# A change to a kernel

A Trainium2 kernel in raw Bass. Each change is traced through the code before it is run; then its result is given, and at the end why.

## The inputs

From the reference program:

~~~python
D_MODEL = 1024
BATCH = 1
SEQ = 512
DEPTH = 2
D_FF = ((8 * D_MODEL // 3 + 127) // 128) * 128
D_CONV = D_MODEL
CONV_WIDTH = 31
CONV_GROUPS = 8
D_RNN = ((4 * D_MODEL // 3 + 127) // 128) * 128
RNN_BLOCKS = 16
RNN_BLOCK = D_RNN // RNN_BLOCKS
RNN_CONV_WIDTH = 4
RG_LRU_C = 8.0
LN_EPS = 1e-5
D_IN = 2 * D_CONV + 2 * D_RNN + 2 * D_MODEL
SPLITS = [D_CONV, 2 * D_CONV, 2 * D_CONV + D_RNN, 2 * D_CONV + 2 * D_RNN, 2 * D_CONV + 2 * D_RNN + D_MODEL]
DEEPNORM_ALPHA = (2 * DEPTH) ** 0.25
DEEPNORM_BETA = (8 * DEPTH) ** -0.25
kernel_name = "hybrid_conformer_conv_rglru_deepnorm"
~~~

The reference program's inputs, by name, type and shape:

~~~text
x: float32 [1, 512, 1024]
ffn1_w_gu: float32 [2, 1024, 5632]
ffn1_w_down: float32 [2, 2816, 1024]
ln1_g: float32 [2, 1024]
ln1_b: float32 [2, 1024]
mix_w_in: float32 [2, 1024, 6912]
mix_b_in: float32 [2, 6912]
conv_dw_w: float32 [2, 31, 1024]
conv_dw_b: float32 [2, 1024]
conv_gn_g: float32 [2, 1024]
conv_gn_b: float32 [2, 1024]
conv_w_proj: float32 [2, 1024, 1024]
rnn_conv_w: float32 [2, 4, 1408]
rnn_conv_b: float32 [2, 1408]
rnn_w_a: float32 [2, 16, 88, 88]
rnn_b_a: float32 [2, 1408]
rnn_w_x: float32 [2, 16, 88, 88]
rnn_b_x: float32 [2, 1408]
rnn_lambda: float32 [2, 1408]
rnn_w_proj: float32 [2, 1408, 1024]
mix_w_out: float32 [2, 1024, 1024]
ln2_g: float32 [2, 1024]
ln2_b: float32 [2, 1024]
ffn2_w_gu: float32 [2, 1024, 5632]
ffn2_w_down: float32 [2, 2816, 1024]
ln3_g: float32 [2, 1024]
ln3_b: float32 [2, 1024]
~~~

## The kernel

This version passes the check below. Parts that the changes do not touch are left out, as marked.

~~~python
import math
import concourse.bass as bass
from concourse import mybir
F32 = mybir.dt.float32
F32R = mybir.dt.float32r
ALU = mybir.AluOpType
ACT = mybir.ActivationFunctionType
P = 128
RING = 4
AHEAD = 3
EPS = 1e-5
L, S, D = 2, 512, 1024
DFF, DRNN = 2816, 1408
TAPS, RTAPS = 31, 4
KD, KF, KR = D // P, DFF // P, DRNN // P
NB = S // P
RB = DRNN // 16
ALPHA = (2 * L) ** 0.25
UW = 1024
FFN_UNITS = 2 * KF + KF
U_FFN = (0, 0)
MIX = FFN_UNITS
U_C, U_RG = MIX, MIX + 2 * KD
U_R = U_RG + KR
G_EARLY = 3
U_G = U_R + 3 * KR + G_EARLY
U_YR = U_G + 2 * KD - G_EARLY
U_YC = U_YR + 2 * KD
U_O = U_YC + KD
U_FFN = (0, U_O + KD)
UPL = U_FFN[1] + FFN_UNITS
assert UPL % RING == 0
HALVES = (slice(0, S // 2), slice(S // 2, S))
N_LAM = 17
R_GROUPS = [[("rx", 0), ("rx", 1), ("rx", 2)]]
for _p in range(0, KR, 2):
    R_GROUPS.append([])
    for _j in (_p, _p + 1):
        if _j < KR:
            R_GROUPS[-1] += [("rx", _j + 3) if _j + 3 < KR else ("g", _j + 3 - KR), ("bda", _j), ("bdx", _j)]
R_UNITS = [u for g in R_GROUPS for u in g]
assert len(R_UNITS) == U_G - U_R
YR_ORDER = [8, 9, 10, 0, 1, 2, 3, 4, 5, 6, 7]
YR_SPLIT = [(0, 6), (6, KR)]
HG_SLOT = {8: 0, 9: 2, 10: 3}
C_SLOT = {0: 1, 1: 0, 2: 3}
VTAPS = TAPS - 2
TAPS_BY = {U_C - 1: 0}
for _i in range(2 * KD):
    TAPS_BY[U_C + _i] = max(0, 72 * (_i - 2) // (2 * KD - 3))
for _i in range(KR):
    TAPS_BY[U_RG + _i] = 72 + 59 * (_i + 1) // KR
for _i in range(U_G - U_R + 1):
    TAPS_BY[U_R + _i] = min(131 + 2 * (_i + 1), 137 + 8 * (max(_i, 2) - 2) // 6, 5 * VTAPS)
for _i in range(U_YR - U_G):
    TAPS_BY[U_G + _i] = 5 * VTAPS + (0, 4, 8, 12, 16, 20, 24, 29, 34, 40, 46, 52, 54)[_i]
for _i in range(2 * KD):
    TAPS_BY[U_YR + _i] = min(TAPS_BY[U_YR - 1] + 3 * _i, KD * VTAPS)
INIT_AT = {U_C + 3: 0, U_G + 1: 5}
for _rel in range(U_C, U_YR + 2 * KD):
    for _c in (1, 2, 3, 4, 6, 7):
        if TAPS_BY[_rel - 1] < _c * VTAPS <= TAPS_BY[_rel]:
            INIT_AT[_rel] = _c
assert len(INIT_AT) == KD and TAPS_BY[U_YR + 2 * KD - 1] == KD * VTAPS
PC = {}
_n = 0
for _name, _w in (("b_c", 2 * KD), ("b_rg", KR), ("b_rx", KR), ("b_g", 2 * KD), ("cw", KD * TAPS), ("cb", KD),
                  ("gg", KD), ("gb", KD), ("rw", KR * RTAPS), ("rb", KR), ("ba", KR), ("bx", KR), ("lam", KR)):
    PC[_name] = _n
    _n += _w
NPAR = _n
SQ_UP = 2.0 ** 60
def adv(q, s, d):
    return q + (s + d) // RING, (s + d) % RING
def trunk(nc, wst, xtok, par, lnp, out):
    sb, at = nc.alloc_sbuf_tensor, nc.alloc_sbuf_tensor_at
# ... lines 77 to 79 left out
    x_hi = sb("x_hi", [P, KD, S], F32R)
    x_lo = sb("x_lo", [P, KD, S], F32R)
    res = sb("res", [P, NB, D], F32)
    a_hi = sb("a_hi", [P, RING, S], F32R)
    a_lo = sb("a_lo", [P, RING, S], F32R)
# ... lines 85 to 93 left out
    A0 = nc.sbuf_base - 23040 * 4
    gates = at("gates", [P, 2 * KD, S], F32, offset=A0)
    hgm = at("hgm", [P, KR, S], F32, offset=A0 + 32768)
    cpad = at("cpad", [P, KD, TAPS - 1 + S], F32, offset=A0 + 55296)
    ct = at("ct", [P, 6, S], F32, offset=A0 + 72640)
    rxp = at("rxp", [P, 2, RTAPS - 1 + S], F32, offset=A0 + 84928)
    tx = at("tx", [P, 1, S], F32, offset=A0 + 89056)
    h = at("h", [P, KF, S], F32, offset=A0)
    sg = at("sg", [P, 1, S], F32, offset=A0 + 45056)
    yb = at("yb", [P, 2, D], F32, offset=A0 + 47104)
    gb = at("gb", [P, 2, D], F32, offset=A0 + 55296)
    sq = at("sq", [P, D], F32, offset=A0 + 63488)
    yg = at("yg", [P, D], F32, offset=A0 + 67584)
    gsq, grs = ct[:, 2], ct[:, 3]
    sgc = tx[:, 0]
    rcf = [gates[:, 11], gates[:, 12], gates[:, 13], gates[:, 14], hgm[:, 8]]
    accs = [(hgm[:, 9], hgm[:, 10]), (hgm[:, 7], hgm[:, 8]), (hgm[:, 9], hgm[:, 10]), (hgm[:, 7], hgm[:, 8]),
            (hgm[:, 9], hgm[:, 10]), (ct[:, 4], ct[:, 5]), (ct[:, 0], ct[:, 1]), (ct[:, 4], ct[:, 5])]
    RT = [[gates[:, 15], tx[:, 0], ct[:, 0], ct[:, 1]], [ct[:, 2], ct[:, 3], ct[:, 4], ct[:, 5]]]
    bank = [nc.alloc_psum_tensor(f"bank{i}", [P, S], F32) for i in range(8)]
    sem = nc.alloc_semaphore
    raw_landed = [sem(f"raw_landed{i}") for i in range(RING)]
    res_landed = [sem(f"res_landed{b}") for b in range(NB)]
    par_landed, gb_landed = sem("par_landed"), sem("gb_landed")
    out_written = sem("out_written")
    consts, eps_ready = sem("consts"), sem("eps_ready")
    settled = sem("settled")
# ... lines 121 to 133 left out
    rchi_ready, rclo_ready = sem("rchi_ready"), sem("rclo_ready")
    ra_done, rs_done, rv_done, ru_done, hg_done = (sem(x) for x in ("ra_done", "rs_done", "rv_done", "ru_done", "hg_done"))
    gate_done = sem("gate_done")
    cs_hi, cs_lo, hs_hi, hs_lo = (sem(x) for x in ("cs_hi", "cs_lo", "hs_hi", "hs_lo"))
    mr_done, mc_done, m_done = sem("mr_done"), sem("mc_done"), sem("m_done")
    C_HMUL, C_CMUL, C_GELU, C_RX, C_RA, C_GATE, C_M, C_MR, C_Y = 2, 2, 4, 2, 2, 4, 2, 2, NB
    def U(q, s):
        return q * RING + s
    def q0(l, rel):
        return l * (UPL // RING) + rel // RING, rel % RING
    def one(t, i):
        return t[:, bass.ds(i, 1)].rearrange("p a n -> p (a n)")
    def col(name, l, i):
        return pr[:, bass.ds(l * NPAR + (i + PC[name]), 1)]
    def conv_out(g):
        return cpad[:, bass.ds(g, 1), TAPS - 1:].rearrange("p a n -> p (a n)")
    def hg_pair(j):
        return (x_hi[:, j], x_lo[:, j]) if j < KD else (a_hi[:, HG_SLOT[j]], a_lo[:, HG_SLOT[j]])
    def c_pair(j):
        return (a_hi[:, C_SLOT[j]], a_lo[:, C_SLOT[j]]) if j in C_SLOT else (x_hi[:, j], x_lo[:, j])
    def unit_cols(rel):
        if U_R <= rel < U_G:
            return 3 * P if R_UNITS[rel - U_R][0] in ("bda", "bdx") else UW
        if U_YR <= rel < U_YC:
            k0, k1 = YR_SPLIT[(rel - U_YR) % 2]
            return (k1 - k0) * P
        return UW
    def r_done(l, kind, j):
        return l * UPL + (U_R + R_UNITS.index((kind, j)) + RING + 1)
    def done(l, rel):
        return l * UPL + (rel + RING + 1)
    def g_rel(i):
        return U_R + R_UNITS.index(("g", i)) if i < G_EARLY else U_G + i - G_EARLY
    def g_bank(i):
        return bank[6 + i % 2] if i in (2, 3) else bank[(4, 5, 1, 3)[i % 4]]
    def f32(ap):
        return ap.bitcast(F32)
    def settle(eng):
        eng.sem_inc(settled, 1)
    with nc.Block() as block:
        @block.sync
        def _(sp):
            def load(q, s, cols=UW):
                sp.wait_ge(lo_ready, U(q, s) + 1)
                sp.dma_start(w_raw[:, s, 0:cols],
                             wst[bass.ds(U(q, s), 1), :, 0:cols].rearrange("u p n -> (u p) n")
                             ).then_inc(raw_landed[s], 16)
            def loads(q, s, n):
                with sp.Fori(0, n // RING) as it:
                    for i in range(RING):
                        load(*adv(q + it, s, i))
                for i in range(n // RING * RING, n):
                    load(*adv(q, s, i))
# ... lines 187 to 237 left out
        def _(act):
# ... lines 239 to 245 left out
            def split(q, s, cols=UW):
                act.wait_ge(raw_landed[s], q * 16 + 16)
                act.wait_ge(unit_done, U(q, s) + 1)
                act.activation(w_hi[:, s, 0:cols], w_raw[:, s, 0:cols], ACT.Copy).then_inc(hi_ready, 1)
            def asplit(q, s, src, k, n):
                act.wait_ge(unit_done, U(q, s) + 1)
                act.activation(a_hi[:, s], one(src, k), ACT.Copy).then_inc(ahi_ready, 1)
            def xt(l, n, b):
                for i in range(2):
                    act.wait_ge(xpose_done, l * 24 + (KD + 8 * n + 2 * b + i + 1))
                    act.activation(x_hi[:, 4 * i:4 * i + 4, b * P:(b + 1) * P],
                                   bank[2 * b + i][:].rearrange("p (k n) -> p k n", k=4), ACT.Copy
                                   ).then_inc(xhi_ready, 1)
            def ln_square(l, n, b):
                X, st = l * 12 + (4 * n + b), lns[:, b % 2]
                act.wait_ge(ln_chain, X * 4 + 3)
                if b:
                    act.wait_ge(lnsq_done, X)
                act.activation(sq[:], yb[:, b % 2], ACT.Square, bias=st[:, 2:3], accum_out=st[:, 3:4]
                               ).then_inc(lnsq_done, 1)
            def tail(l, n, q, s):
                ln_square(l, n, 0)
                ln_square(l, n, 1)
                xt(l, n, 0)
                ln_square(l, n, 2)
                xt(l, n, 1)
                split(*adv(q, s, 0))
                split(*adv(q, s, 1))
                ln_square(l, n, 3)
            def resume(l, n, q, s):
                split(*adv(q, s, 2))
                xt(l, n, 2)
                xt(l, n, 3)
            def ffn(l, f):
                q, s = q0(l, U_FFN[f])
                def pair(q, s, t, down):
                    T = l * (2 * KF) + (f * KF + t)
                    for i in range(2):
                        split(*adv(q, s, AHEAD + i))
                        if down[i] is not None:
                            asplit(*adv(q, s, AHEAD + i), h, down[i], None)
                    act.wait_ge(unit_done, U(q, s) + (RING + 1))
                    act.wait_ge(hmul_done, T + C_HMUL)
                    act.activation(sg[:, 0], bank[down[2]][:], ACT.Silu).then_inc(silu_done, 1)
# ... lines 290 to 308 left out
                if f == 0:
                    resume(l, 0, *adv(qd, sd, KF))
            def gn_square(l, g):
                act.wait_ge(xc_done, l * KD + g + 1)
                act.activation(gsq, conv_out(g), ACT.Square).then_inc(sq_done, 1)
            def gn_rstd(l, g):
                act.wait_ge(var_done, l * KD + g + 1)
                act.activation(grs, bank[7][:], ACT.Ln, bias=epsb[:]).then_inc(gln_done, 1)
                act.wait_ge(gln_done, l * KD + g + 1)
                act.activation(grs, grs, ACT.Exp, scale=-0.5).then_inc(grs_done, 1)
            def gn_silu(l, g):
                act.wait_ge(gy_done, l * KD + g + 1)
                act.activation(conv_out(g), conv_out(g), ACT.Silu, bias=col("gb", l, g), scale=col("gg", l, g)
                               ).then_inc(gn_done, 1)
            def hg_hi(l, j):
                act.activation(hg_pair(j)[0], hgm[:, j], ACT.Copy).then_inc(hs_hi, 1)
            def c_hi(l, j):
                act.wait_ge(gn_done, l * KD + j + 1)
                act.activation(c_pair(j)[0], conv_out(j), ACT.Copy).then_inc(cs_hi, 1)
            act.wait_ge(eps_ready, 1)
            xt(0, -1, 0)
            for s in range(AHEAD - 1):
                act.wait_ge(raw_landed[s], 16)
                act.activation(w_hi[:, s], w_raw[:, s], ACT.Copy).then_inc(hi_ready, 1)
                if s == 0:
                    xt(0, -1, 1)
            with act.Fori(0, L) as l:
                resume(l, -1, *q0(l, 0))
                ffn(l, 0)
                def ahead(rel):
                    split(*q0(l, rel + AHEAD), unit_cols(rel + AHEAD))
                def conv_init(rel):
                    if rel not in INIT_AT:
                        return
                    c = INIT_AT[rel]
                    act.wait_ge(cmul_done, l * KD + (c + 1 + C_CMUL))
                    if c == 0:
                        act.wait_ge(pads_ready, l * 2 + 1)
                    elif c in (5, 6):
                        act.wait_ge(hg_done, l * KR + (c + 5))
                    elif c >= 2:
                        act.wait_ge(conv_done, l * KD + (c - 1))
                    act.activation(accs[c][0], cpad[:, c, 0:S], ACT.Identity, bias=col("cb", l, c),
                                   scale=col("cw", l, c * TAPS)).then_inc(init_done, 1)
                    act.activation(accs[c][1], cpad[:, c, 1:1 + S], ACT.Copy, scale=col("cw", l, c * TAPS + 1)
                                   ).then_inc(init_done, 1)
                def c_gate(j):
                    act.wait_ge(unit_done, done(l, U_C + 2 * j + 1))
                    act.wait_ge(cmul_done, l * KD + (j + C_CMUL))
                    act.activation(sgc, bank[2 * (j % 2) + 1][:], ACT.Sigmoid,
                                   bias=col("b_c", l, j * 2 + 1)).then_inc(csig_done, 1)
                for i in range(2 * KD):
                    ahead(U_C + i)
                    conv_init(U_C + i)
                    if i % 2 == 0 and i:
                        c_gate(i // 2 - 1)
                def rg_gelu(j):
                    act.wait_ge(unit_done, done(l, U_RG + j))
                    act.activation(gates[:, j], bank[j % 4][:], ACT.Gelu_apprx_tanh,
                                   bias=col("b_rg", l, j)).then_inc(gelu_done, 1)
                def norm_steps(i, g):
                    if i % 4 == 2:
                        gn_square(l, g)
                    if i % 4 == 3:
                        gn_rstd(l, g)
                for i in range(KR):
# ... lines 375 to 380 left out
                    if i in (4, 8):
                        gn_silu(l, i // 4 - 1)
                    norm_steps(i, i // 4)
                def rx_evac(j):
                    act.wait_ge(unit_done, r_done(l, "rx", j))
                    act.wait_ge(pads_ready, l * 2 + 2)
                    if j >= 2:
                        act.wait_ge(rc_done, l * KR + (j - 1))
                    act.activation(rxp[:, j % 2, RTAPS - 1:], bank[4 + j % 2][:], ACT.Identity,
                                   bias=col("b_rx", l, j)).then_inc(rx_done, 1)
                def rc_hi(j):
                    act.wait_ge(rc_done, l * KR + (j + 1))
                    if j >= 4:
                        act.wait_ge(unit_done, r_done(l, "bdx", j - 3))
                    act.activation(a_hi[:, j % 4], rcf[j % 5], ACT.Copy).then_inc(rchi_ready, 1)
                def r_sigmoids(js):
                    for j in js:
                        r, i, a, v = RT[j % 2]
                        act.wait_ge(unit_done, r_done(l, "bdx", j))
                        if j >= 2:
                            act.wait_ge(hg_done, l * KR + (j - 1))
                        act.activation(r, bank[j % 2][:], ACT.Sigmoid, bias=col("ba", l, j)).then_inc(ra_done, 1)
                        act.activation(i, bank[2 + j % 2][:], ACT.Sigmoid, bias=col("bx", l, j)).then_inc(ra_done, 1)
                def r_exps(js, between=None):
                    n = l * (KR * 5) + (5 * js[0] + 2 * len(js) + C_RA * 5)
                    act.wait_ge(ra_done, n)
                    for m, j in enumerate(js):
                        r, i, a, v = RT[j % 2]
                        act.activation(a, r, ACT.Exp, scale=sp8[:, 1, bass.ds(l * KR + j, 1)]).then_inc(ra_done, 1)
                        act.wait_ge(ra_done, n + (3 * m + 1))
                        act.activation(v, a, ACT.Square).then_inc(ra_done, 1)
                        act.activation(r, r, ACT.Tanh, scale=sp8[:, 0, bass.ds(l * KR + j, 1)]).then_inc(ra_done, 1)
                        if m == 0 and between is not None:
                            rc_hi(between)
                def r_sqrts(js):
                    for j in js:
                        v = RT[j % 2][3]
                        act.wait_ge(rv_done, l * (KR * 2) + (2 * (js[-1] + 1) if j == js[0] else 2 * (j + 1)))
                        act.activation(v, v, ACT.Sqrt, scale=SQ_UP).then_inc(rs_done, 1)
                def gate(i):
                    act.wait_ge(unit_done, done(l, g_rel(i)))
                    act.wait_ge(hg_done, l * KR + min(i + 1, KR))
                    act.activation(gates[:, i], g_bank(i)[:], ACT.Sigmoid, bias=col("b_g", l, i)
                                   ).then_inc(gate_done, 1)
                rel = U_R
# ... lines 426 to 477 left out
                for i in range(G_EARLY, 2 * KD):
                    ahead(g_rel(i))
                    conv_init(g_rel(i))
                    if i == 3:
                        r_sigmoids(last)
                    else:
                        gate(i - 1)
                    if i == 4:
                        r_exps(last)
                    if i == 5:
                        r_sqrts(last)
                    if i == 12:
                        gn_silu(l, 3)
                    if i >= 8:
                        norm_steps(i, i // 4 + 1)
                    if i == 12:
                        for j in HG_SLOT:
                            hg_hi(l, j)
                act.wait_ge(unit_done, done(l, U_YR - 1))
                for j in range(KD):
                    hg_hi(l, j)
                for i in range(2 * KD):
                    ahead(U_YR + i)
                    conv_init(U_YR + i)
                    if i == 0:
                        gate(2 * KD - 1)
                    if i % 4 == 0:
                        if i != 4:
                            gn_silu(l, i // 4 + (4 if i == 0 else 3))
                    if i == 13:
                        c_hi(l, 0)
                    if i == 15:
                        c_hi(l, 1)
                        c_hi(l, 2)
                    if i >= 4:
                        norm_steps(i, i // 4 + 4)
                act.wait_ge(unit_done, done(l, U_YC - 1))
                for j in range(3, KD - 1):
                    c_hi(l, j)
                gn_silu(l, KD - 1)
                c_hi(l, KD - 1)
                for i in range(KD):
                    ahead(U_YC + i)
                def o_tile(k):
                    act.wait_ge(m_done, l * KD + (k + 1 + C_M))
                    act.wait_ge(unit_done, done(l, U_O + (max(k - RING, -1) if k else -RING)))
                    act.activation(a_hi[:, q0(l, U_O + k)[1]], hgm[:, k], ACT.Copy).then_inc(ahi_ready, 1)
                for k in range(AHEAD):
                    o_tile(k)
                for k in range(AHEAD, KD):
                    split(*q0(l, U_O + k))
                    o_tile(k)
                tail(l, 1, *q0(l, U_O + KD))
                resume(l, 1, *q0(l, U_O + KD))
                ffn(l, 1)
        @block.vector
        def _(dve):
# ... lines 535 to 539 left out
            def split(q, s, cols=UW):
                dve.wait_ge(hi_ready, U(q, s) + 1)
                dve.tensor_tensor(w_lo[:, s, 0:cols], w_raw[:, s, 0:cols], f32(w_hi[:, s, 0:cols]),
                                  ALU.subtract).then_inc(lo_ready, 1)
            def asplit(s, src, k, n):
                dve.wait_ge(ahi_ready, n + 1)
                dve.tensor_tensor(a_lo[:, s], one(src, k), f32(a_hi[:, s]), ALU.subtract).then_inc(alo_ready, 1)
            def ln_sums(l, n, b):
                X = l * 12 + (4 * n + b)
# ... lines 549 to 563 left out
            def ln_gain(l, n, b):
                X = l * 12 + (4 * n + b)
                y, st = yb[:, b % 2], lns[:, b % 2]
                dve.wait_ge(ln_chain, X * 4 + 3)
                if b == 0:
                    dve.wait_ge(gb_landed, l * 48 + (16 * n + 16))
                else:
                    dve.wait_ge(y_ready, X + C_Y)
                dve.scalar_tensor_tensor(yg[:], y, st[:, 2:3], gb[:, 0], ALU.add, ALU.mult).then_inc(ln_chain, 1)
            def ln_out(l, n, b):
                X = l * 12 + (4 * n + b)
                dve.wait_ge(ln_chain, X * 4 + 4)
                dve.wait_ge(rstd_ready, X + 1)
                dve.scalar_tensor_tensor(res[:, b], yg[:], lns[:, b % 2, 5:6], gb[:, 1], ALU.mult, ALU.add
                                         ).then_inc(y_ready, 1)
            def xt(l, n, b):
                for i in range(2):
                    dve.wait_ge(xhi_ready, l * 24 + (KD + 8 * n + 2 * b + i + 1))
                    at = (slice(None), slice(4 * i, 4 * i + 4), slice(b * P, (b + 1) * P))
                    dve.tensor_tensor(x_lo[at], bank[2 * b + i][:].rearrange("p (k n) -> p k n", k=4),
                                      f32(x_hi[at]), ALU.subtract).then_inc(xlo_ready, 1)
            def tail(l, n, q, s):
                for b in range(2):
# ... lines 587 to 599 left out
            def resume(l, n, q, s):
                split(*adv(q, s, 2))
                xt(l, n, 2)
                xt(l, n, 3)
# ... lines 604 to 607 left out
                def link(ins):
                    steps[0] += 1
                    ins.then_inc(lam_dve, 1)
                    dve.wait_ge(lam_dve, l * N_LAM + steps[0])
# ... lines 612 to 628 left out
            def ffn(l, f):
                q, s = q0(l, U_FFN[f])
                N0 = l * (2 * KF + KD) + f * (KF + KD)
                def pair(q, s, t, down, bk):
                    T = l * (2 * KF) + (f * KF + t)
                    for i in range(2):
                        split(*adv(q, s, AHEAD + i))
                        if down[i] is not None:
                            asplit(adv(q, s, AHEAD + i)[1], h, down[i], N0 + down[i])
                    dve.wait_ge(silu_done, T + 1)
                    dve.wait_ge(unit_done, U(*adv(q, s, 1)) + (RING + 1))
                    dve.tensor_tensor(one(h, t), bank[bk + 1][:], sg[:, 0], ALU.mult).then_inc(hmul_done, 1)
                with dve.Fori(0, KF // 2 - 1) as it:
                    pair(*adv(q + it, s, 0), it * 2, (None, None), 0)
# ... lines 643 to 661 left out
            def taps(l, rel):
                for n in range(TAPS_BY[rel - 1], TAPS_BY[rel]):
                    c, k = n // VTAPS, n % VTAPS + 2
                    T = l * (KD * VTAPS) + n
                    acc = accs[c][k % 2]
                    if k < 4:
                        dve.wait_ge(init_done, l * (2 * KD) + (2 * c + k - 1))
                    else:
                        dve.wait_ge(tap_done, T - 1)
                    dve.scalar_tensor_tensor(acc, cpad[:, c, k:k + S], col("cw", l, c * TAPS + k), acc,
                                             ALU.mult, ALU.add).then_inc(tap_done, 1)
                    if k == TAPS - 1:
                        dve.wait_ge(tap_done, T + 1)
                        dve.tensor_tensor(conv_out(c), *accs[c], ALU.add).then_inc(conv_done, 1)
            def gn_center(l, g):
                dve.wait_ge(mean_done, l * KD + g + 1)
                dve.tensor_tensor(conv_out(g), conv_out(g), bank[6][:], ALU.subtract).then_inc(xc_done, 1)
            def gn_scale(l, g):
                dve.wait_ge(grs_done, l * KD + g + 1)
                dve.tensor_tensor(conv_out(g), conv_out(g), grs, ALU.mult).then_inc(gy_done, 1)
            dve.memset(epsb[:], EPS).then_inc(eps_ready, 1)
            xt(0, -1, 0)
# ... lines 684 to 687 left out
            with dve.Fori(0, L) as l:
# ... lines 689 to 694 left out
                def ahead(rel):
                    split(*q0(l, rel + AHEAD), unit_cols(rel + AHEAD))
                def c_gated(j):
                    dve.wait_ge(csig_done, l * KD + (j + 1))
                    dve.scalar_tensor_tensor(conv_out(j), bank[2 * (j % 2)][:], col("b_c", l, 2 * j), sgc,
                                             ALU.add, ALU.mult).then_inc(cmul_done, 1)
                for i in range(2 * KD):
                    ahead(U_C + i)
                    if i % 2 == 0 and i:
                        c_gated(i // 2 - 1)
                    taps(l, U_C + i)
                def norm_steps(i, g):
                    if i % 4 == 1:
                        gn_center(l, g)
                    if i % 4 == 3:
                        gn_scale(l, g)
# ... lines 711 to 719 left out
                def rconv(j):
                    n = l * (KR * 3) + 3 * j
                    dve.wait_ge(rx_done, l * KR + (j + 1 + C_RX))
                    if j >= 5:
                        dve.wait_ge(rclo_ready, l * KR + (j - 4))
                        dve.wait_ge(rv_done, l * (KR * 2) + (2 * ((j - 5) // 2 * 2) + (j - 5) % 2 + 1))
                    w = lambda k: col("rw", l, RTAPS * j + k)
                    src = lambda k: rxp[:, j % 2, k:k + S]
                    dst = rcf[j % 5]
                    dve.tensor_scalar(dst, src(0), w(0), col("rb", l, j), ALU.mult, ALU.add).then_inc(rtap_done, 1)
                    for k in range(1, RTAPS):
                        dve.wait_ge(rtap_done, n + k)
                        dve.scalar_tensor_tensor(dst, src(k), w(k), dst, ALU.mult, ALU.add
                                                 ).then_inc(rtap_done if k < RTAPS - 1 else rc_done, 1)
                def rc_lo(j):
                    dve.wait_ge(rchi_ready, l * KR + (j + 1))
                    dve.tensor_tensor(a_lo[:, j % 4], rcf[j % 5], f32(a_hi[:, j % 4]), ALU.subtract
                                      ).then_inc(rclo_ready, 1)
                def r_inputs(js):
                    for j in js:
                        r, i, a, v = RT[j % 2]
                        dve.wait_ge(ra_done, l * (KR * 5) + (5 * js[0] + 2 * (j - js[0]) + 2 + C_RA * 5))
                        dve.tensor_tensor(i, i, rcf[j % 5], ALU.mult).then_inc(rv_done, 1)
                def r_squares(js):
                    for m, j in enumerate(js):
                        r, i, a, v = RT[j % 2]
                        dve.wait_ge(ra_done, l * (KR * 5) + (5 * js[0] + 2 * len(js) + 3 * (m + 1) + C_RA * 5))
                        dve.scalar_tensor_tensor(v, v, 1.0, r, ALU.add, ALU.mult).then_inc(rv_done, 1)
                def r_scans(js):
                    n = l * (KR * 2) + 2 * js[0]
                    for j in js:
                        r, i, a, v = RT[j % 2]
                        dve.wait_ge(rs_done, l * KR + (j + 1))
                        dve.scalar_tensor_tensor(v, v, SQ_UP ** -0.5, i, ALU.mult, ALU.mult).then_inc(ru_done, 1)
                    for m, j in enumerate(js):
                        r, i, a, v = RT[j % 2]
                        dve.wait_ge(ru_done, n + (m + 1))
                        dve.tensor_tensor_scan(r, a, v, 0.0, ALU.mult, ALU.add).then_inc(ru_done, 1)
                    for m, j in enumerate(js):
                        r = RT[j % 2][0]
                        dve.wait_ge(ru_done, n + (len(js) + m + 1))
                        dve.wait_ge(gelu_done, l * KR + (j + 1 + C_GELU))
                        dve.tensor_tensor(hgm[:, j], r, gates[:, j], ALU.mult).then_inc(hg_done, 1)
                rel = U_R
                for i in range(3):
                    ahead(rel + i)
                    if i:
                        rconv(i - 1)
                    if i == 1:
                        gn_scale(l, 2)
                    if i == 2:
                        rc_lo(0)
                    taps(l, rel + i)
                rel += 3
                for p in range(0, KR - 1, 2):
                    old = [p - 2, p - 1] if p else []
                    for i in range(6):
                        ahead(rel + i)
                        if i == 0 and p == 0:
                            rc_lo(1)
                        if i == 0:
                            rconv(p + 2)
                            r_inputs(old)
                        if i == 1:
                            rc_lo(p + 2)
                            if p + 3 < KR:
                                rconv(p + 3)
                        if i == 2 and old:
                            r_squares(old)
                        if i == 3:
                            if p + 3 < KR:
                                rc_lo(p + 3)
                            if old:
                                r_scans(old)
                        taps(l, rel + i)
                    rel += 6
                old, last = [KR - 3, KR - 2], [KR - 1]
                for i in range(3):
                    ahead(rel + i)
                    (r_inputs, r_squares, r_scans)[i](old)
                def hg_lo(j, n):
                    dve.wait_ge(hs_hi, l * KR + (n + 1))
                    dve.tensor_tensor(hg_pair(j)[1], hgm[:, j], f32(hg_pair(j)[0]), ALU.subtract).then_inc(hs_lo, 1)
                def c_lo(j):
                    dve.wait_ge(cs_hi, l * KD + (j + 1))
                    dve.tensor_tensor(c_pair(j)[1], conv_out(j), f32(c_pair(j)[0]), ALU.subtract).then_inc(cs_lo, 1)
                for i in range(G_EARLY, 2 * KD):
                    ahead(g_rel(i))
                    if i < 6:
                        (r_inputs, r_squares, r_scans)[i - 3](last)
                    if i > 8 and i % 4 == 1:
                        norm_steps(i, i // 4 + 1)
                    if i == 12:
                        for m, j in enumerate(HG_SLOT):
                            hg_lo(j, m)
                    taps(l, g_rel(i))
                    if i > 8 and i % 4 == 3:
                        norm_steps(i, i // 4 + 1)
                def mix_r(f):
                    dve.wait_ge(unit_done, done(l, U_YR + 2 * f + 1))
                    dve.wait_ge(gate_done, l * (2 * KD) + (2 * f + 2 + C_GATE))
                    g = gates[:, 2 * f + 1]
                    dve.tensor_tensor(g, bank[(2, 0)[f % 2]][:], g, ALU.mult).then_inc(mr_done, 1)
                for m in range(KD):
                    hg_lo(m, len(HG_SLOT) + m)
                for i in range(2 * KD):
                    ahead(U_YR + i)
                    if i % 2 == 0 and i:
                        mix_r(i // 2 - 1)
                    if i > 4 and i % 4 == 1:
                        norm_steps(i, i // 4 + 4)
                    taps(l, U_YR + i)
                    if i == 13:
                        c_lo(0)
                    if i == 15:
                        c_lo(1)
                        c_lo(2)
                    if i > 4 and i % 4 == 3:
                        norm_steps(i, i // 4 + 4)
                def mix(f):
                    dve.wait_ge(unit_done, done(l, U_YC + f))
                    g = gates[:, 2 * f]
                    dve.tensor_tensor(g, bank[(1, 3)[f % 2]][:], g, ALU.mult).then_inc(mc_done, 1)
                    dve.wait_ge(mc_done, l * KD + (f + 1))
                    dve.wait_ge(mr_done, l * KD + (f + 1 + C_MR))
                    dve.tensor_tensor(hgm[:, f], g, gates[:, 2 * f + 1], ALU.add).then_inc(m_done, 1)
                mix_r(KD - 1)
                for j in range(3, KD):
                    c_lo(j)
                for i in range(KD):
                    ahead(U_YC + i)
                    if i:
                        mix(i - 1)
                mix(KD - 1)
                N0 = l * (2 * KF + KD) + KF
                for k in range(AHEAD):
                    asplit(q0(l, U_O + k)[1], hgm, k, N0 + k)
                for k in range(AHEAD, KD):
                    split(*q0(l, U_O + k))
                    asplit(q0(l, U_O + k)[1], hgm, k, N0 + k)
                tail(l, 1, *q0(l, U_O + KD))
                resume(l, 1, *q0(l, U_O + KD))
                ffn(l, 1)
        @block.tensor
        def _(pe):
            pe.sem_inc(unit_done, RING)
            def products(dst, tiles, first, last):
                for i, (sh, sl, mh, ml) in enumerate(tiles):
                    f, z = first and i == 0, last and i == len(tiles) - 1
                    pe.matmul(dst, sh, mh, start=f, stop=False)
                    pe.matmul(dst, sh, ml, start=False, stop=False)
                    ins = pe.matmul(dst, sl, mh, start=False, stop=z)
                return ins
            def wtile(s, i):
                return w_hi[:, s, i * P:(i + 1) * P], w_lo[:, s, i * P:(i + 1) * P]
            def in_part(s, dst, tok):
                return products(dst[:, tok], [(*wtile(s, k), x_hi[:, k, tok], x_lo[:, k, tok]) for k in range(KD)],
                                True, True)
            def in_unit(q, s, dst):
                pe.wait_ge(lo_ready, U(q, s) + (RING + 1))
                in_part(s, dst, slice(0, S)).then_inc(unit_done, 1)
            def out_unit(q, s, n, b, first, last):
                for i in range(2):
                    ins = products(bank[2 * b + i][:], [(a_hi[:, s, b * P:(b + 1) * P], a_lo[:, s, b * P:(b + 1) * P],
                                                         w_hi[:, s, i * S:i * S + S], w_lo[:, s, i * S:i * S + S])],
                                   first, last)
                return ins
            def xpose(l, n, b):
                pe.wait_ge(y_ready, l * 12 + (4 * n + b + 1 + C_Y))
                for i in range(2):
                    for k in range(4):
                        ins = pe.transpose(bank[2 * b + i][:, k * P:(k + 1) * P],
                                           res[:, b, (4 * i + k) * P:(4 * i + k + 1) * P], ident[:])
                    ins.then_inc(xpose_done, 1)
            def first_units(l, n, q, s):
                pe.wait_ge(xlo_ready, l * 24 + (8 * n + KD + 4))
                for half in range(2):
# ... lines 897 to 905 left out
                    if half == 0:
                        pe.wait_ge(xlo_ready, l * 24 + (8 * n + KD + 8))
            def projection(l, n, rel, N0, K, banks01_free):
                q, s = q0(l, rel)
                def ready(k, q, s):
                    pe.wait_ge(lo_ready, U(q, s) + (RING + 1))
                    pe.wait_ge(alo_ready, N0 + k + 1)
                def whole(k, q, s, first=False):
                    ready(k, q, s)
                    for b in (2, 3, 0, 1):
                        if first and b == 0:
                            banks01_free()
                        ins = out_unit(q, s, N0, b, first, False)
                    ins.then_inc(unit_done, 1)
# ... lines 920 to 941 left out
            def ffn(l, f):
                q, s = q0(l, U_FFN[f])
                def pair(it, t, first=0):
                    pe.wait_ge(hmul_done, l * (2 * KF) + it * 2 + (f * KF + t + 1))
                    for i in range(first, 2):
                        in_unit(*adv(q + it, s, 2 * t + i), bank[2 * t + i])
                pair(0, 1, 1)
                with pe.Fori(1, KF // 2) as it:
                    pair(it, 0)
                    pair(it, 1)
                projection(l, 2 * f, U_FFN[f] + 2 * KF, l * (2 * KF + KD) + f * (KF + KD), KF,
                           lambda: pe.wait_ge(hmul_done, l * (2 * KF) + (f * KF + KF + C_HMUL)))
            def gn_mean(l, g):
                pe.wait_ge(conv_done, l * KD + g + 1)
                pe.matmul(bank[6][:], avg[:], conv_out(g), start=True, stop=True).then_inc(mean_done, 1)
            def gn_var(l, g):
                pe.wait_ge(sq_done, l * KD + g + 1)
                pe.matmul(bank[7][:], avg[:], gsq, start=True, stop=True).then_inc(var_done, 1)
# ... lines 960 to 962 left out
            with pe.Fori(0, L) as l:
                first_units(l, -1, *q0(l, 0))
                ffn(l, 0)
                def c_group(it, first):
                    q, s = q0(l, U_C)
                    for i in range(first, 4):
                        if i % 2 == 0 or i == first:
                            pe.wait_ge(cmul_done, l * KD + it * 2 + (i // 2 + 1))
                        in_unit(*adv(q + it, s, i), bank[i])
# ... lines 972 to 974 left out
                def rg_group(it, n):
                    q, s = q0(l, U_RG)
                    for i in range(n):
                        if i % 2 == 0:
                            pe.wait_ge(cmul_done, l * KD + (KD - 1 + i // 2 + C_CMUL))
                        pe.wait_ge(gelu_done, l * KR + it * 4 + (i + 1))
                        in_unit(*adv(q + it, s, i), bank[i])
                        if i == 0:
                            gn_mean(l, it)
                        if i == 2:
                            gn_var(l, it)
# ... lines 986 to 988 left out
                for i, (kind, j) in enumerate(R_UNITS):
# ... lines 990 to 1001 left out
                    if kind == "bda":
                        if j < 2:
                            pe.wait_ge(gelu_done, l * KR + (KR + C_GELU))
                        else:
                            pe.wait_ge(ra_done, l * (KR * 5) + (5 * (j // 2 * 2 - 2) + 2 * (j % 2 + 1) + C_RA * 5))
                        pe.wait_ge(rclo_ready, l * KR + min(j + 2, KR))
                    pe.wait_ge(lo_ready, U(q, s) + (RING + 1))
                    near = [t for t in (j - 1, j, j + 1) if 0 <= t < KR]
                    products(bank[(0 if kind == "bda" else 2) + j % 2][:],
                             [(*wtile(s, t - j + 1), a_hi[:, t % 4], a_lo[:, t % 4]) for t in near], True, True
                             ).then_inc(unit_done, 1)
                def g_group(it, stats=True):
                    q, s = q0(l, U_G + 4 - G_EARLY)
                    for i in range(4):
                        if i == 2:
                            pe.wait_ge(ra_done, l * (KR * 5) + (5 * (KR - 3) + 4 + C_RA * 5))
                        pe.wait_ge(gate_done, l * (2 * KD) + it * 4 + (i + 5))
                        in_unit(*adv(q + it, s, i), g_bank(i + 4))
                        if i == 0 and stats:
                            gn_mean(l, it + 2)
                        if i == 2 and stats:
                            gn_var(l, it + 2)
                pe.wait_ge(gln_done, l * KD + 3)
                in_unit(*q0(l, U_G), g_bank(3))
                g_group(0, False)
                with pe.Fori(1, 3) as it:
                    g_group(it)
                def yr_tile(it, ff, first=False, stats=True):
                    q, s = q0(l, U_YR)
                    pe.wait_ge(mr_done, l * KD + it * 2 + (ff + 1))
                    for i, (k0, k1) in enumerate(YR_SPLIT):
                        qq, ss = adv(q + it, s, 2 * ff + i)
                        pe.wait_ge(lo_ready, U(qq, ss) + (RING + 1))
                        for k in range(k0, k1):
                            if first:
                                pe.wait_ge(hs_lo, l * KR + (k + 1))
                            ins = products(bank[(2, 0)[ff]][:], [(*wtile(ss, k - k0), *hg_pair(YR_ORDER[k]))],
                                           k == 0, k == KR - 1)
                        ins.then_inc(unit_done, 1)
                        if i == 0 and stats:
                            (gn_mean, gn_var)[ff](l, it + 4)
                pe.wait_ge(ra_done, l * (KR * 5) + (5 * (KR - 1) + 2 + C_RA * 5))
                yr_tile(0, 0, True, False)
                yr_tile(0, 1, False, False)
                with pe.Fori(1, KD // 2) as it:
                    yr_tile(it, 0)
                    yr_tile(it, 1)
                def yc_tile(q, s, i, n, first=False):
                    pe.wait_ge(m_done, n)
                    qq, ss = adv(q, s, i)
                    pe.wait_ge(lo_ready, U(qq, ss) + (RING + 1))
                    for k in range(KD):
                        if first:
                            pe.wait_ge(cs_lo, l * KD + (k + 1))
                        ins = products(bank[(1, 3)[i % 2]][:], [(*wtile(ss, k), *c_pair(k))], k == 0, k == KD - 1)
                    ins.then_inc(unit_done, 1)
                q, s = q0(l, U_YC)
# ... lines 1059 to 1061 left out
                for i in range(4):
                    yc_tile(q + 1, s, i, l * KD + (i + 5))
                projection(l, 1, U_O, l * (2 * KF + KD) + KF, KD,
                           lambda: pe.wait_ge(m_done, l * KD + (KD + C_M)))
                ffn(l, 1)
def _units(np, i):
    W = np.zeros((L, UPL, P, UW), np.float32)
    def tiles(w, cols):
        K = w.shape[0] // P
        return [w[:, c:c + P].reshape(K, P, P).transpose(1, 0, 2).reshape(P, K * P) for c in cols]
# ... lines 1072 to 1082 left out
        gates = []
# ... lines 1084 to 1113 left out
def _params(np, i):
    A = np.zeros((P, L, NPAR), np.float32)
    def put(name, l, v, at=0, step=1):
        v = v.reshape(v.shape[0] // P, P, -1).transpose(1, 0, 2)
        n = v.shape[1] * v.shape[2]
        A[:, l, PC[name] + at:PC[name] + at + step * (n - 1) + 1:step] = v.reshape(P, n)
# ... lines 1120 to 1139 left out
def kernel(**inputs):
# ... lines 1141 to 1156 left out
    args = [nc.dram_tensor(n, a.shape, F32, kind="ExternalInput").ap() for n, a in arrays.items()]
    out = nc.dram_tensor("out", (S, D), F32, kind="ExternalOutput").ap()
# ... lines 1159 to 1162 left out
~~~

## The check

Each version is built for the chip and then run in the instruction-level simulator with its race detector on. The run must end, and the outputs must be finite and agree with the reference within bounds. A version can fail by a data race, a semaphore race, a deadlock, NaN or inf, wrong values, a read of memory that it has not written, or a refusal by the build. The simulator fills memory that was never written with NaN and refuses most reads of bytes that still belong to an earlier tile. The race detector takes semaphore waits and drains, with what follows from them, as order. Queue order serves between TensorE's matmuls and transposes, except in the row-tile case below; on another engine it does not order a compute instruction's write after an earlier compute instruction's read, whatever the distance. It also counts as data races, when nothing orders them, two engines on one PSUM bank and 32-partition quadrant, reads included; two matmuls from different row tiles of one tiling mode into one bank and quadrant; and two Pool instructions in which different Q7 cores both read or both write the same 16 partitions, the cores being counted from each operand's start partition. A wait on an engine's compute instruction covers its earlier compute instructions. Most reads of SBUF or PSUM bytes last written under another tensor's name are refused, padding included.

## Change 1, to the kernel above

~~~diff
--- before.py
+++ after.py
@@ -40,9 +40,9 @@
             R_GROUPS[-1] += [("rx", _j + 3) if _j + 3 < KR else ("g", _j + 3 - KR), ("bda", _j), ("bdx", _j)]
 R_UNITS = [u for g in R_GROUPS for u in g]
 assert len(R_UNITS) == U_G - U_R
-YR_ORDER = [8, 9, 10, 0, 1, 2, 3, 4, 5, 6, 7]
+YR_ORDER = [7, 8, 9, 10, 0, 1, 2, 3, 4, 5, 6]
 YR_SPLIT = [(0, 6), (6, KR)]
-HG_SLOT = {8: 0, 9: 2, 10: 3}
+HG_SLOT = {7: 1, 8: 0, 9: 2, 10: 3}
 C_SLOT = {0: 1, 1: 0, 2: 3}
 VTAPS = TAPS - 2
 TAPS_BY = {U_C - 1: 0}
@@ -52,11 +52,13 @@
     TAPS_BY[U_RG + _i] = 72 + 59 * (_i + 1) // KR
 for _i in range(U_G - U_R + 1):
     TAPS_BY[U_R + _i] = min(131 + 2 * (_i + 1), 137 + 8 * (max(_i, 2) - 2) // 6, 5 * VTAPS)
+for _i in range(4):
+    TAPS_BY[U_G - 4 + _i] = 5 * VTAPS + (2, 4, 5, 6)[_i]
 for _i in range(U_YR - U_G):
-    TAPS_BY[U_G + _i] = 5 * VTAPS + (0, 4, 8, 12, 16, 20, 24, 29, 34, 40, 46, 52, 54)[_i]
+    TAPS_BY[U_G + _i] = 5 * VTAPS + (10, 14, 17, 21, 25, 29, 33, 38, 42, 46, 50, 54, 57)[_i]
 for _i in range(2 * KD):
-    TAPS_BY[U_YR + _i] = min(TAPS_BY[U_YR - 1] + 3 * _i, KD * VTAPS)
-INIT_AT = {U_C + 3: 0, U_G + 1: 5}
+    TAPS_BY[U_YR + _i] = min(TAPS_BY[U_YR - 1] + 10 * _i // 3, KD * VTAPS)
+INIT_AT = {U_C + 3: 0, U_G - 5: 5}
 for _rel in range(U_C, U_YR + 2 * KD):
     for _c in (1, 2, 3, 4, 6, 7):
         if TAPS_BY[_rel - 1] < _c * VTAPS <= TAPS_BY[_rel]:
@@ -108,7 +110,7 @@
     sgc = tx[:, 0]
     rcf = [gates[:, 11], gates[:, 12], gates[:, 13], gates[:, 14], hgm[:, 8]]
     accs = [(hgm[:, 9], hgm[:, 10]), (hgm[:, 7], hgm[:, 8]), (hgm[:, 9], hgm[:, 10]), (hgm[:, 7], hgm[:, 8]),
-            (hgm[:, 9], hgm[:, 10]), (ct[:, 4], ct[:, 5]), (ct[:, 0], ct[:, 1]), (ct[:, 4], ct[:, 5])]
+            (hgm[:, 9], hgm[:, 10]), (gates[:, 12], gates[:, 13]), (ct[:, 0], ct[:, 1]), (ct[:, 4], ct[:, 5])]
     RT = [[gates[:, 15], tx[:, 0], ct[:, 0], ct[:, 1]], [ct[:, 2], ct[:, 3], ct[:, 4], ct[:, 5]]]
     bank = [nc.alloc_psum_tensor(f"bank{i}", [P, S], F32) for i in range(8)]
     sem = nc.alloc_semaphore
@@ -148,7 +150,7 @@
     def conv_out(g):
         return cpad[:, bass.ds(g, 1), TAPS - 1:].rearrange("p a n -> p (a n)")
     def hg_pair(j):
-        return (x_hi[:, j], x_lo[:, j]) if j < KD else (a_hi[:, HG_SLOT[j]], a_lo[:, HG_SLOT[j]])
+        return (a_hi[:, HG_SLOT[j]], a_lo[:, HG_SLOT[j]]) if j in HG_SLOT else (x_hi[:, j], x_lo[:, j])
     def c_pair(j):
         return (a_hi[:, C_SLOT[j]], a_lo[:, C_SLOT[j]]) if j in C_SLOT else (x_hi[:, j], x_lo[:, j])
     def unit_cols(rel):
@@ -344,8 +346,10 @@
                     act.wait_ge(cmul_done, l * KD + (c + 1 + C_CMUL))
                     if c == 0:
                         act.wait_ge(pads_ready, l * 2 + 1)
-                    elif c in (5, 6):
-                        act.wait_ge(hg_done, l * KR + (c + 5))
+                    elif c == 5:
+                        act.wait_ge(rv_done, l * (KR * 2) + 14)
+                    elif c == 6:
+                        act.wait_ge(hg_done, l * KR + KR)
                     elif c >= 2:
                         act.wait_ge(conv_done, l * KD + (c - 1))
                     act.activation(accs[c][0], cpad[:, c, 0:S], ACT.Identity, bias=col("cb", l, c),
@@ -397,15 +401,20 @@
                     for j in js:
                         r, i, a, v = RT[j % 2]
                         act.wait_ge(unit_done, r_done(l, "bdx", j))
+                        pair = 2 * (j // 2 * 2 - 2) + (j % 2 + 1)
                         if j >= 2:
-                            act.wait_ge(hg_done, l * KR + (j - 1))
+                            act.wait_ge(rv_done, l * (KR * 2) + (pair + 2))
                         act.activation(r, bank[j % 2][:], ACT.Sigmoid, bias=col("ba", l, j)).then_inc(ra_done, 1)
+                        if j >= 2:
+                            act.wait_ge(ru_done, l * (KR * 2) + pair)
                         act.activation(i, bank[2 + j % 2][:], ACT.Sigmoid, bias=col("bx", l, j)).then_inc(ra_done, 1)
                 def r_exps(js, between=None):
                     n = l * (KR * 5) + (5 * js[0] + 2 * len(js) + C_RA * 5)
                     act.wait_ge(ra_done, n)
                     for m, j in enumerate(js):
                         r, i, a, v = RT[j % 2]
+                        if j >= 2:
+                            act.wait_ge(ru_done, l * (KR * 2) + (2 * (j // 2 * 2 - 2) + (j % 2 + 3)))
                         act.activation(a, r, ACT.Exp, scale=sp8[:, 1, bass.ds(l * KR + j, 1)]).then_inc(ra_done, 1)
                         act.wait_ge(ra_done, n + (3 * m + 1))
                         act.activation(v, a, ACT.Square).then_inc(ra_done, 1)
@@ -494,28 +503,26 @@
                         for j in HG_SLOT:
                             hg_hi(l, j)
                 act.wait_ge(unit_done, done(l, U_YR - 1))
-                for j in range(KD):
+                for j in range(KR - len(HG_SLOT)):
                     hg_hi(l, j)
                 for i in range(2 * KD):
                     ahead(U_YR + i)
                     conv_init(U_YR + i)
                     if i == 0:
                         gate(2 * KD - 1)
-                    if i % 4 == 0:
-                        if i != 4:
-                            gn_silu(l, i // 4 + (4 if i == 0 else 3))
-                    if i == 13:
-                        c_hi(l, 0)
+                        gn_silu(l, 4)
                     if i == 15:
-                        c_hi(l, 1)
-                        c_hi(l, 2)
-                    if i >= 4:
-                        norm_steps(i, i // 4 + 4)
+                        for j in C_SLOT:
+                            c_hi(l, j)
+                    if i % 4 == 0 and i > 3:
+                        gn_square(l, i // 4 + 4)
+                    if i % 4 == 1 and i > 4:
+                        gn_rstd(l, i // 4 + 4)
+                    if i % 4 == 2 and i > 4:
+                        gn_silu(l, i // 4 + 4)
                 act.wait_ge(unit_done, done(l, U_YC - 1))
-                for j in range(3, KD - 1):
+                for j in range(3, KD):
                     c_hi(l, j)
-                gn_silu(l, KD - 1)
-                c_hi(l, KD - 1)
                 for i in range(KD):
                     ahead(U_YC + i)
                 def o_tile(k):
@@ -754,12 +761,11 @@
                     for m, j in enumerate(js):
                         r, i, a, v = RT[j % 2]
                         dve.wait_ge(ru_done, n + (m + 1))
-                        dve.tensor_tensor_scan(r, a, v, 0.0, ALU.mult, ALU.add).then_inc(ru_done, 1)
+                        dve.tensor_tensor_scan(hgm[:, j], a, v, 0.0, ALU.mult, ALU.add).then_inc(ru_done, 1)
                     for m, j in enumerate(js):
-                        r = RT[j % 2][0]
                         dve.wait_ge(ru_done, n + (len(js) + m + 1))
                         dve.wait_ge(gelu_done, l * KR + (j + 1 + C_GELU))
-                        dve.tensor_tensor(hgm[:, j], r, gates[:, j], ALU.mult).then_inc(hg_done, 1)
+                        dve.tensor_tensor(hgm[:, j], hgm[:, j], gates[:, j], ALU.mult).then_inc(hg_done, 1)
                 rel = U_R
                 for i in range(3):
                     ahead(rel + i)
@@ -820,22 +826,20 @@
                     dve.wait_ge(gate_done, l * (2 * KD) + (2 * f + 2 + C_GATE))
                     g = gates[:, 2 * f + 1]
                     dve.tensor_tensor(g, bank[(2, 0)[f % 2]][:], g, ALU.mult).then_inc(mr_done, 1)
-                for m in range(KD):
+                for m in range(KR - len(HG_SLOT)):
                     hg_lo(m, len(HG_SLOT) + m)
                 for i in range(2 * KD):
                     ahead(U_YR + i)
                     if i % 2 == 0 and i:
                         mix_r(i // 2 - 1)
-                    if i > 4 and i % 4 == 1:
-                        norm_steps(i, i // 4 + 4)
+                    if i % 4 == 3 and i < 12:
+                        gn_center(l, i // 4 + 5)
                     taps(l, U_YR + i)
-                    if i == 13:
-                        c_lo(0)
+                    if i % 4 == 1 and i > 4:
+                        gn_scale(l, i // 4 + 4)
                     if i == 15:
-                        c_lo(1)
-                        c_lo(2)
-                    if i > 4 and i % 4 == 3:
-                        norm_steps(i, i // 4 + 4)
+                        for j in C_SLOT:
+                            c_lo(j)
                 def mix(f):
                     dve.wait_ge(unit_done, done(l, U_YC + f))
                     g = gates[:, 2 * f]
@@ -850,9 +854,10 @@
                     ahead(U_YC + i)
                     if i:
                         mix(i - 1)
+                N0 = l * (2 * KF + KD) + KF
+                asplit(q0(l, U_O)[1], hgm, 0, N0)
                 mix(KD - 1)
-                N0 = l * (2 * KF + KD) + KF
-                for k in range(AHEAD):
+                for k in range(1, AHEAD):
                     asplit(q0(l, U_O + k)[1], hgm, k, N0 + k)
                 for k in range(AHEAD, KD):
                     split(*q0(l, U_O + k))
@@ -1038,14 +1043,18 @@
                             ins = products(bank[(2, 0)[ff]][:], [(*wtile(ss, k - k0), *hg_pair(YR_ORDER[k]))],
                                            k == 0, k == KR - 1)
                         ins.then_inc(unit_done, 1)
-                        if i == 0 and stats:
-                            (gn_mean, gn_var)[ff](l, it + 4)
+                        if i == 0 and stats and ff == 0:
+                            gn_var(l, it + 4)
+                        if i == 0 and stats and ff == 1:
+                            gn_mean(l, it + 5)
                 pe.wait_ge(ra_done, l * (KR * 5) + (5 * (KR - 1) + 2 + C_RA * 5))
                 yr_tile(0, 0, True, False)
-                yr_tile(0, 1, False, False)
-                with pe.Fori(1, KD // 2) as it:
+                yr_tile(0, 1)
+                with pe.Fori(1, KD // 2 - 1) as it:
                     yr_tile(it, 0)
                     yr_tile(it, 1)
+                yr_tile(KD // 2 - 1, 0)
+                yr_tile(KD // 2 - 1, 1, False, False)
                 def yc_tile(q, s, i, n, first=False):
                     pe.wait_ge(m_done, n)
                     qq, ss = adv(q, s, i)
~~~

### Trace

1. The hunks in order.
- YR_ORDER, HG_SLOT: hgm[7] moves from the x pair to a_hi/a_lo slot 1.
- TAPS_BY: new values at U_G-4..U_G-1, U_G+i and U_YR+i; conv 5 init moves from U_G+1 to U_G-5.
- accs[5]: ct[4], ct[5] become gates[12], gates[13].
- hg_pair: selects by HG_SLOT.
- conv_init: c=5 waits on rv_done 14, c=6 on hg_done 11.
- r_sigmoids, r_exps: waits on rv_done and ru_done replace hg_done.
- ACT YR loop: 7 hg_hi instead of 8; gn_square, gn_rstd, gn_silu and c_hi move.
- r_scans: the scan writes hgm[j], and the product is in place.
- DVE YR loop: the same moves for hg_lo, gn_center, gn_scale, c_lo; one asplit before the last mix.
- PE yr_tile: gn_var and gn_mean swapped, loop ends peeled.

2. Unit numbers. With KD=8, KF=22, KR=11: MIX=66, U_C=66, U_RG=82, U_R=93, U_G=93+33+3=129, U_YR=142, U_YC=158, U_O=166. VTAPS=29. R_UNITS has 36 entries: 3, then five groups of 6 (offsets 3..32), then one group of 3 for j=10 (offsets 33..35).

3. The tap table. At U_R+i the formula is min(131+2(i+1), 137+8(max(i,2)-2)//6, 145). At i=8: 149, 145, 145, so 145 is reached at U_R+8 and kept. The new loop then sets U_G-4 = U_R+32 to 147, U_R+33 to 149, U_R+34 to 150, U_R+35 to 151. U_G becomes 155, U_G+5 174, U_YR-1 = U_G+12 202. U_YR+8 is 228 and U_YR+9 is 232. The asserted total 8·29=232 holds.

4. INIT_AT. c=1..4 cross 29, 58, 87, 116 at or before U_R, as previously. c=6 needs 174: U_G+4 is 170, U_G+5 is 174, so it is keyed there. c=7 needs 203: U_YR is 202, U_YR+1 is 205. With c=0 and c=5 that makes eight keys, so the assert holds.

5. Does DVE call `taps` for every unit whose count rises? The DVE code after `rel = U_R`:
 - first loop, offsets 0..2, ends in `taps(l, rel + i)`;
 - `for p in range(0, KR - 1, 2)`: p=0,2,4,6,8, six trips each, offsets 3..32, each ending in `taps(l, rel + i)`;
 - `old, last = [KR - 3, KR - 2], [KR - 1]`, then `for i in range(3): ahead(rel + i)` and `(r_inputs, r_squares, r_scans)[i](old)`. Offsets 33..35, with no call of taps, and no hunk adds one;
 - `for i in range(G_EARLY, 2 * KD)`: g_rel(3)=U_G onward, with `taps(l, g_rel(i))`.
 Before the change offsets 33..35 all held 145, so nothing was due there. Now U_R+33 owes n=147,148, U_R+34 owes n=149 and U_R+35 owes n=150. `taps` covers only `range(TAPS_BY[rel - 1], TAPS_BY[rel])`, so the U_G call starts at TAPS_BY[U_G-1]=151 and does not catch up.

6. What the omission does, layer l=0. Offset 32 issues n=145 (k=2) and n=146 (k=3), both by `dve.wait_ge(init_done, ...)`. Every earlier n is issued, so tap_done ends at 147 increments. The next call, U_G, starts at n=151: c=5, k=151-145+2=8, so the branch is `dve.wait_ge(tap_done, T - 1)` with T=151, i.e. tap_done >= 150. The increments come from `.then_inc(tap_done, 1)` in `taps` on DVE alone in the printed code. DVE is waiting for increments that only later DVE instructions could give. The value stays at 147, and DVE stops for good.

7. Could the hidden lines supply the taps? The region from `rel = U_R` on DVE to `mix_r` is printed whole. The gaps in DVE (711 to 719 and earlier) lie before rconv is defined. Nothing missing stands between offsets 32 and U_G.

8. Can something fail before this point? First conv 5's init at U_G-5 = U_R+31. It writes gates[12] = rcf[1] and gates[13] = rcf[2], last used by j=6 and j=7. `r_inputs` increments rv_done to 13 and 14 for the pair 6,7 (base 12), issued at p=8, i=0, offset 27. The wait of 14 covers both reads, and rconv(10) writes rcf[0], not these. That rv_done value also follows ra_done, whose sigmoids wait for bdx 7, so the rc_hi and rc_lo reads are behind it. The calls in ACT lines 426 to 477 are left out; if the conv_init call were absent there, DVE would stop even earlier on init_done, still a hang.

9. r_sigmoids. For j=4: pair = 2·(4-2)+1 = 5. The wait rv_done >= 7 is r_squares of j=2 (base 4, inputs 5,6, squares 7,8), the last read of r since the scan no longer writes it. The wait ru_done >= 5 is j=2's product reading i (base 4). r_exps waits ru_done >= 4+3 = 7, the scan of j=2 reading a and v. For j=10, `j//2*2-2`=8, base 16: 19, 17 and 19 by the same sum. Each named increment is the last reader.

10. Scan into hgm[j]. hgm[8] is also rcf[4], read for j=9. The scan of j=8 waits on ru_done 17; that product waits rs_done 9, and r_sqrts waits `2 * (js[-1] + 1)` = 20 for the first of pair 8,9, which includes r_inputs of 9 at rv_done 18. So the overwrite follows the read. The in-place product waits for ru_done n+len(js)+m+1, its own scan, satisfying the Trainium skill's Vector-engine warning that a same-engine read after write needs a semaphore.

11. hgm[9], hgm[10] served accs[4]; conv 4 ended at U_R+8, before the scans of 9 and 10, with DVE's own waits on `rtap_done` and `ru_done` between. gates[7..10] and gates[15] are untouched by the new accs.

12. Places after U_G: hg_hi slots, c_hi order, the gn_mean/gn_var swap in yr_tile and the early asplit. All of them follow the stopped DVE stream: conv 5 never finishes, conv_done stays at 5, and `ahead(U_G + 1)` on DVE is never reached, so lo_ready starves the SP loads and PE too. None is met first.

13. Weighing. The new schedule assigns four taps of conv 5 (k=4..7) to three units where DVE calls no taps. That would have been a wrong sum, but the counted wait turns it into a stop: tap_done 147 against 150, on every schedule, in layer 0. No earlier race was found in the changed waits. The forecast is a hang of DVE, with the other engines waiting behind it.

Verdict before the run: it deadlocks (chance of passing: 3 in 100).

### Result

The version deadlocked.

~~~text
DeadlockException: Deadlock detected!
simulate(): machine quiescent with 41 timeline(s) still parked — deadlock:
  core 0 I-11021: parked on SemWait { wait: SyncWait { sync_type: semaphore, id: 115, ant_name: Some("lo_ready"), wait_mode: sem_ge_reg, wait_value: None, wait_reg: Some("PE_tmp_11018") }, receive_overhead_ns: 29 }
  c
~~~

## Trying a fix

Steps 5 and 6 found it: PE's parked `lo_ready` wait is downstream of DVE stopping at `tap_done` 147 against 150. The message, cut after its first timeline, does not show DVE. The repair must issue n=147..150 at offsets 33..35, where `TAPS_BY` places them.

~~~diff
--- before.py
+++ after.py
@@ -804,4 +804,5 @@
                     ahead(rel + i)
                     (r_inputs, r_squares, r_scans)[i](old)
+                    taps(l, rel + i)
                 def hg_lo(j, n):
                     dve.wait_ge(hs_hi, l * KR + (n + 1))
~~~

The three calls cover the ranges 147 to 148, 149 and 150, so the `U_G` call finds every earlier tap issued and its wait can be met. The accumulators gates[12] and gates[13] are outside `RT` and are no `gates[:, j]` with j up to 10, so `r_scans` does not touch them. The main risk is the left-out ACT code: conv 5 needs a `conv_init` call at `U_G - 5` there. Later waits in the moved normalisation steps also count out, so a pass is likelier than not. Chance of passing: 77 in 100.

The patched version passed the check.

The run confirms that issuing n = 147 to 150 at offsets 33..35 removes the hang, and that the rest of change 1 passes with it; the patched version was not run on a chip. The forecast left the ACT call for conv 5 open, as it lies in left-out lines; the pass shows that its init is issued. The patch cures the fault, since every tap of conv 5 is now issued, and it takes back no part of the change.

## Why change 1 failed

The deciding rule comes from the code: a wait on a semaphore that only its own engine raises, as DVE alone raises `tap_done`, needs those increments issued ahead of it on that queue. Before the change `TAPS_BY` stayed at 145 through offsets 33..35, so those units owed nothing. A chip would hang too (not run); the Trainium skill's page on debugging hangs lists unsatisfiable semaphore waits among the causes.

The trace in hindsight. Steps 5 and 6 decided it, and they hold. Recounted, the table values, the 36 units and the waits of steps 8 to 10 agree with the printed code. The result settles that no earlier failure stops the run, and the patched version, which keeps the rest of the change, settles the places after U_G that step 12 left unexamined, as far as the check goes. The trace named no second fault, and none showed.

To carry over. When a schedule table is given work at units where it had none, confirm that every loop serving those units calls the consumer. Here a consumer that takes only the difference from the previous entry never catches up, and its counted wait then hangs.
